# Two-layer transformer trunk with delta-rule mixing, sparse attention and feed-forward

A Trainium2 kernel in Tile, and a series of changes to it. Each change is traced through the code, then its result is given.

`trunk` keeps the activations as eight `xt` tiles of 128 channels by 512 tokens and runs two layers, each a mixing block (`layer`) followed by a feed-forward block (`ffn`). Weights arrive by DMA, are split into high and low parts by ScalarE and mostly VectorE, and are multiplied three ways into PSUM by TensorE. The generator `ada` builds the modulation columns `mods` and `na` from `ada_w` and `scol`; the opening runs four halves of it, and the rest is pulled as `side` between pieces of other work. Tiles come from tagged pools with fixed slot counts, such as one slot for each of `ab0` to `ab2` and two banks for each PSUM tag. The framework derives semaphores and slot releases from the order in which the code reads and writes each tile.

## The inputs

The reference program's inputs, by name, type and shape:

~~~text
x: float32 [1, 512, 1024]
c: float32 [1, 1024]
norm_mix: float32 [2, 1024]
norm_ffn: float32 [2, 1024]
ada_w: float32 [2, 1024, 6144]
ada_b: float32 [2, 6144]
w_in: float32 [2, 1024, 3220]
attn_sinks: float32 [2, 4]
cmp_k_w1: float32 [2, 2048, 256]
cmp_k_w2: float32 [2, 256, 64]
cmp_v_w1: float32 [2, 2048, 256]
cmp_v_w2: float32 [2, 256, 64]
cmp_pe_k: float32 [2, 32, 64]
cmp_pe_v: float32 [2, 32, 64]
gdn_conv_w: float32 [2, 4, 1536]
gdn_A_log: float32 [2, 4]
gdn_dt_bias: float32 [2, 4]
gdn_norm: float32 [2, 128]
w_out: float32 [2, 1024, 1024]
w_gate_up: float32 [2, 1024, 5632]
w_down: float32 [2, 2816, 1024]
final_norm: float32 [1024]
~~~

## The kernel

This version passes the check below. Parts that the changes do not touch are left out, as marked.

~~~python
from contextlib import ExitStack, contextmanager, nullcontext
import numpy as np
import concourse.bass as bass
import concourse.tile as tile
from concourse import mybir
F32 = mybir.dt.float32
F32R = mybir.dt.float32r
AF = mybir.ActivationFunctionType
OP = mybir.AluOpType
AX = mybir.AxisListType
PSUM = bass.MemoryType.PSUM
D = 1024
S = 512
DEPTH = 2
NK = 8
NB = 4
NH = 4
HD = 64
CD = 128
D_FF = 2816
NF = D_FF // 128
NCMP = 31
CMPW = 32
EPS = 1e-6
NEG = -1e30
SCALE = HD ** -0.5
AQ, AK, AV, BQ, BKC, BKS, BVS, BKW, BVW, CQKV, CZ, CAB = (
    0, 256, 384, 512, 768, 896, 960, 1024, 1088, 1164, 2700, 3212)
BASE = {'ST': 'VGVV',
# ... lines 30 to 115 left out
KS = [{'fh': 1,
# ... lines 117 to 168 left out
KN = {}
def stage(i):
    KN.clear()
    KN.update(BASE)
    KN.update(KS[i])
def _consts():
# ... lines 175 to 177 left out
    i = np.arange(128)[None, :]
    parts["ident"] = (i == j).astype(f)
    parts["one"] = np.ones((128, 1), f)
    parts["inc"] = (j <= i).astype(f)
# ... lines 182 to 188 left out
    prev = np.where(i > j, f(0), f(NEG)).astype(f)
    parts["mfull"] = np.concatenate([np.zeros((128, 384), f), diag], axis=1)
    parts["mband"] = np.concatenate([prev, diag], axis=1)
    n = np.arange(NCMP)[None, None, :]
    t = (np.arange(NB) * 128)[None, :, None] + np.arange(128)[:, None, None]
# ... lines 194 to 199 left out
    low = (j % 32 >= 16).astype(f)
    parts["half"] = np.concatenate([1 - low, low], axis=1)
    parts["corner"] = low * (np.arange(32)[None, :] < 16).astype(f)
    parts["cos"] = np.concatenate([cos] * 4, axis=0)
    parts["sin"] = np.concatenate([-sin, sin, -sin, sin], axis=0)
    parts["eye16"] = np.broadcast_to(np.eye(16, dtype=f).reshape(1, 256), (128, 256))
    at, cols = {}, 0
    for name, a in parts.items():
        at[name] = (cols, a.shape[1])
        cols += a.shape[1]
    return np.ascontiguousarray(np.concatenate(list(parts.values()), axis=1)), at
CONSTS, CONST_AT = _consts()
def trunk(ctx, tc, I, out, dbg=None):
    stage(0)
    nc = tc.nc
    V, A, G, T = nc.vector, nc.scalar, nc.gpsimd, nc.tensor
    dbg = dbg or {}
    cp = ctx.enter_context(tc.tile_pool(name="cp", bufs=1))
    xp = ctx.enter_context(tc.tile_pool(name="xp", bufs=1))
    b8 = ctx.enter_context(tc.tile_pool(name="b8", bufs=1))
    wr = ctx.enter_context(tc.tile_pool(name="wr", bufs=2))
    wp = ctx.enter_context(tc.tile_pool(name="wp", bufs=2))
    c8 = ctx.enter_context(tc.tile_pool(name="c8", bufs=1))
    ab = ctx.enter_context(tc.tile_pool(name="ab", bufs=1))
    s2 = ctx.enter_context(tc.tile_pool(name="s2", bufs=16))
    sm = ctx.enter_context(tc.tile_pool(name="sm", bufs=1))
    ps = ctx.enter_context(tc.tile_pool(name="ps", bufs=3, space=PSUM))
    BANKS = dict(mm=2, gd=2, tp=2, po=2)
    def P(tag, name):
        return ps.tile([128, 512], F32, tag=tag, name=name, bufs=BANKS[tag])
    SLOTS = {n: KN[n] for n in ('u', 'g', 'vn', 'st', 'pt')}
    SLOT_OF = dict(ssq="st", vn="vn", st="st", ptt="pt", ee="pt")
    for n in ("gsq", "dt", "td", "pq", "p64", "osq", "kd"):
        SLOT_OF[n] = "g"
    def S2(name, dt=F32):
        tag = SLOT_OF.get(name, "u")
        return s2.tile([128, 512], dt, tag=tag, name=name, bufs=SLOTS[tag])
    def B8(tag, name, shape=(128, 4, 512), dt=F32):
        n = int(np.prod(shape[1:]))
        t = b8.tile([128, 2048], dt, tag=tag, name=name)
        t = t[:, :n]
        if len(shape) == 3:
            t = t.rearrange("p (a b) -> p a b", a=shape[1])
        return t
    AB3 = ("ab0", "ab1", "ab2")
    turns = {}
    def AB(name, shape=(128, 1024), dt=F32, tag=None, tags=AB3):
        if tag is None:
            turns[tags] = turns.get(tags, -1) + 1
            tag = tags[turns[tags] % len(tags)]
        pool = c8 if tag == "kvx" else ab
        t = pool.tile([128, 1024], dt, tag=tag, name=name)
        return t.rearrange("p (a b) -> p a b", a=shape[1]) if len(shape) == 3 else t
    def small(name, n, bufs=2):
        return sm.tile([128, n], F32, tag=name, name=name, bufs=bufs)
    E = dict(V=V, G=G, A=A, T=T)
    marks = []
    @contextmanager
    def behind(on=True):
        with ExitStack() as e:
            for i in marks if on else ():
                e.enter_context(tc.issue_after(i.ins))
            yield
    def prio(name):
        o = KN["p_" + name]
        return tc.high_priority(offset=o) if o else nullcontext()
    def mm(o, l, r, start=True, stop=True):
        return T.matmul(o, l, r, start=start, stop=stop)
    def cpy(e, o, i):
        if e == 'A':
            A.activation(o, i, AF.Copy)
        else:
            E[e].tensor_copy(o, i)
    def view4(t):
        return t.rearrange("p (a b) -> p a b", a=4)
    cst = cp.tile([128, CONST_AT["eye16"][0]], F32, name="cst")
    def const(name):
        a, n = CONST_AT[name]
        return cst[:, a:a + n]
    ident = const("ident")
    nv = 113
    vrow = [S2(f"vrow{l}") for l in range(DEPTH)]
    vcol = [cp.tile([128, nv], F32, name=f"vcol{l}") for l in range(DEPTH)]
    mods = [cp.tile([128, 48], F32, name=f"mods{l}") for l in range(DEPTH)]
    na = [cp.tile([128, 8], F32, name=f"na{i}") for i in range(2 * DEPTH)]
    hsc = cp.tile([128, DEPTH, 12], F32, name="hsc")
    mhalf = cp.tile([128, 16], F32, name="mhalf")
    onesd = cp.tile([128, 2], F32, name="onesd")
    scol = cp.tile([128, 8], F32, name="scol")
    cst_ = [cp.tile([128, 128], F32, name=f"cs{j}") for j in range(2)]
    xws = [cp.tile([128, 2, 4, 32], F32, name=f"xw{j}") for j in range(2)]
    kc = cp.tile([128, 64], F32, name="kc")
    vcb = cp.tile([128, 2, 128], F32, name="vcb")
    for t in cst_ + xws + [kc, vcb]:
        G.memset(t, 0.0)
    def rows(ap, n):
        return ap.rearrange("(r c) -> r c", c=128)[:n]
    def load_vrows(l):
        v = vrow[l]
        nc.sync.dma_start(v[0:8, :128], rows(I["norm_mix"][l], 8))
        nc.sync.dma_start(v[8:16, :128], rows(I["norm_ffn"][l], 8))
        nc.sync.dma_start(v[16:64, :128], rows(I["ada_b"][l], 48))
        nc.sync.dma_start(v[64:112, :128], I["gdn_conv_w"][l].rearrange("w (r c) -> (w r) c", c=128))
        nc.sync.dma_start(v[112:113, :128], rows(I["gdn_norm"][l], 1))
    xin = [B8(f"q{2 + j}", f"xin{j}", (128, 2, 1024)) for j in range(2)]
    crow = S2("crow")
    def load_x(j):
        nc.sync.dma_start(xin[j], I["x"][0, 256 * j:256 * j + 256].rearrange("(b p) c -> p b c", p=128))
    def load_ident():
        nc.sync.dma_start(cst[:, 0:128], I["consts"][:, 0:128])
    def load_c():
        nc.sync.dma_start(crow[0:8, :128], rows(I["c"][0], 8))
    def turn_c():
        p = P("tp", "pv")
        T.transpose(p[:, :8], crow[0:8, :128], ident[0:8, 0:8])
        A.activation(scol, p[:, :8], AF.Silu)
    V.memset(mhalf, -0.5)
    V.memset(onesd, 1.0 / D)
    def turn_vrows(l, n=113):
        p = P("tp", "pv")
        T.transpose(p[:, :n], vrow[l][0:n, :128], ident[0:n, 0:n])
        V.tensor_copy(vcol[l][:, :n], p[:, :n])
    def first_vrows():
        load_vrows(0)
        turn_vrows(0)
    STEPS = dict(i=load_ident, c=load_c, x=lambda: load_x(0), y=lambda: load_x(1), t=turn_c, v=first_vrows)
    ORDER = ("icvtxy", "icxytv", "xicyt", "icxtvy", "xicytv", "icxyt", "icxty", "ixcyt")[KN["do"]]
    for q in ORDER:
        STEPS[q]()
    def ada_raw():
        return wr.tile([128, 4, 512], F32, tag="wraw", name="araw")
    def ada_raw2():
        return AB("araw2", (128, 2, 512))
    pend = [] if "v" in ORDER else [first_vrows]
    def ada(l, m, halves=(0, 1), tile_=ada_raw, eng=G):
        for half in halves:
            c0 = m * D + half * 512
            c = m * 8 + half * 4
            k = 0
            acc = None
            while k < NK:
                raw = tile_()
                nk = raw.shape[1]
                nc.sync.dma_start(raw, I["ada_w"][l, k * 128:(k + nk) * 128, c0:c0 + 512]
                                  .rearrange("(k p) c -> p k c", p=128))
                for kk in range(nk):
                    t = raw[:, kk]
                    if eng is T:
                        if k == 0:
                            acc = P("gd", "prow")
                        mm(acc[0:1], scol[:, k:k + 1], t, start=(k == 0), stop=(k == NK - 1))
                        k += 1
                        continue
                    if tile_ is ada_raw:
                        if k == 0:
                            acc = S2("acc")
                        o = acc
                    else:
                        o = t
                    if eng is V and k:
                        V.scalar_tensor_tensor(o, t, scol[:, k:k + 1], acc, op0=OP.mult, op1=OP.add)
                    elif eng is V:
                        V.tensor_scalar(o, t, scol[:, 0:1], None, op0=OP.mult)
                    elif k:
                        A.activation(t, t, AF.Copy, scale=scol[:, k:k + 1])
                        G.tensor_tensor(o, t, acc, op=OP.add)
                    else:
                        A.activation(o, t, AF.Copy, scale=scol[:, 0:1])
                    acc = o
                    k += 1
                if pend:
                    pend.pop()()
                yield
            p = P("tp", "pada")
            if eng is T:
                row = S2("arow")[0:1]
                A.activation(row, acc[0:1], AF.Copy)
                for j in range(4):
                    mm(p[:, j:j + 1], row[:, j * 128:j * 128 + 128], ident[0:1, 0:1])
                V.tensor_add(mods[l][:, c:c + 4], p[:, 0:4], vcol[l][:, 16 + c:20 + c])
            else:
                for j in range(4):
                    T.transpose(p[:, j * 128:j * 128 + 128], acc[:, j * 128:j * 128 + 128], ident)
                V.tensor_reduce(mods[l][:, c:c + 4], view4(p), axis=AX.X, op=OP.add)
                V.tensor_add(mods[l][:, c:c + 4], mods[l][:, c:c + 4], vcol[l][:, 16 + c:20 + c])
            if m in (1, 4):
                i = 2 * l + (m == 4)
                g = (0 if m == 1 else 8) + half * 4
                V.scalar_tensor_tensor(na[i][:, half * 4:half * 4 + 4], mods[l][:, c:c + 4], 1.0, vcol[l][:, g:g + 4],
                                       op0=OP.add, op1=OP.mult)
    def run(g):
        for _ in g:
            pass
    HALF = (slice(0, 256), slice(256, 512), slice(0, 512))
    class Norm:
        def __init__(self, a, b, tags):
            self.a, self.b, self.tags = a, b, tags
            self.last = [None] * 3
            self.h = None
            self.pre, self.ssq = None, S2("ssq")
        def add(self, k, sl=slice(0, 512), eng=V):
            if k == 0:
                A.activation(self.ssq[:, sl], xt[k][:, sl], AF.Square)
                return
            sq = S2("sq")
            A.activation(sq[:, sl], xt[k][:, sl], AF.Square)
            eng.tensor_tensor(self.ssq[:, sl], self.ssq[:, sl], sq[:, sl], op=OP.add)
        def stat(self, i, bank=None):
            with prio("stat"):
                p = P("tp", "pstat")
                for b in range(2):
                    mm(p[:, b:b + 1], self.ssq[:, i * 256 + b * 128:i * 256 + b * 128 + 128], onesd[:, 0:1])
                ms = small("ms", 2)
                V.tensor_scalar(ms, p[:, 0:2], EPS, None, op0=OP.add)
                rs = small("rs", 2)
                G.tensor_tensor(rs, ms, mhalf[:, 0:2], op=OP.pow)
                pb = P("po", "pbc")[:, 0:256] if bank is None else bank[:, HALF[i]]
                for b in range(2):
                    mm(pb[:, b * 128:b * 128 + 128], rs[:, b:b + 1].to_broadcast([128, 128]), ident)
                return pb
        def finish(self, i):
# ... lines 421 to 437 left out
        def parts(self):
            return tuple([self.h[2 * (k // 4) + n][:, k % 4] for k in range(NK)] for n in (0, 1))
    MIX, FFN = ("h0", "h1", "q2", "q3"), ("h0", "h1", "h2", "h3")
    class Last:
        def add(self, k, sl, eng):
            pass
    def norm_mix(l):
        return Norm(na[2 * l], mods[l][:, 0:8], MIX)
    def norm_ffn(l):
        return Norm(na[2 * l + 1], mods[l][:, 24:32], FFN)
    xt = [xp.tile([128, 512], F32, name=f"x{k}") for k in range(NK)]
    for k in range(NK):
        p = P("mm", "px")
        for b in range(NB):
            T.transpose(p[:, b * 128:b * 128 + 128], xin[b // 2][:, b % 2, k * 128:k * 128 + 128], ident)
        A.activation(xt[k], p, AF.Copy)
    first = iter([(b8, t) for t in ("h0", "h1", "q0", "q1")] + [(c8, t) for t in ("ck", "cq", "cv", "cz")])
    def first_raw():
        pool, tag = next(first)
        return pool.tile([128, 4, 512], F32, tag=tag, name="araw")
    def vt_weights(l, eng=G):
        wt = [[], []]
        tl = [(B8("h2", "wth", (128, 7, 276), F32R), B8("h3", "wtl", (128, 7, 276), F32R)),
              (S2("wth7", F32R)[:, :276].unsqueeze(1), S2("wtl7", F32R)[:, :276].unsqueeze(1))]
        for k0, nk in ((0, 3), (3, 3), (6, 2)):
            raw = AB("rawt")[:, :nk * 276].rearrange("p (k c) -> p k c", k=nk)
            for c0, n, o in ((AV, 128, 0), (BVS, 64, 128), (BVW, 76, 192), (CAB, 8, 268)):
                nc.sync.dma_start(raw[:, :, o:o + n], I["w_in"][l, 128 * k0:128 * (k0 + nk), c0:c0 + n]
                                  .rearrange("(k p) c -> p k c", p=128))
            for i, q in ((0, slice(k0, min(k0 + nk, 7))), (1, slice(0, 1)))[:1 + (k0 == 6)]:
                hi, lo = (t[:, q] for t in tl[i])
                n = hi.shape[1]
                src = raw[:, i:i + n]
                A.activation(hi, src, AF.Copy)
                eng.tensor_tensor(lo, src, hi.bitcast(F32), op=OP.subtract)
                for k in range(n):
                    wt[0].append(hi[:, k])
                    wt[1].append(lo[:, k])
        return wt
    norm = norm_mix(0)
# ... lines 478 to 481 left out
    if KN['fo'] >= 2:
        norm.pre.append(bank)
    fin = [norm.finish(i) for i in range(2)] if KN['fo'] < 2 else [norm.finish(2)]
    for n, (half, m) in enumerate(((0, 1), (0, 0), (1, 0), (1, 1))):
        if n == KN["rt"]:
            vt = vt_weights(0, E[KN["wl"]])
        if n == 2 and KN["fo"] in (1, 3):
            for f in fin:
                for _ in range(5):
                    next(f)
        run(ada(0, m, (half,), first_raw, E[KN["ST"][n]]))
    for f in fin:
        run(f)
    marks.extend(norm.last)
    def raw_piece(w, r0, nk, c0, n):
        raw = wr.tile([128, 2048], F32, tag="wraw", name="wraw")
        v = raw[:, :nk * n].rearrange("p (k c) -> p k c", k=nk)
        nc.sync.dma_start(v, w[r0:r0 + 128 * nk, c0:c0 + n].rearrange("(k p) c -> p k c", p=128))
        return v
    def split(src, to=None, eng=V):
        with prio("split"):
            nk, n = src.shape[1], src.shape[2]
            if to is not None:
                hi, lo = to
            else:
                hi, lo = (wp.tile([128, 1024], F32R, tag=t, name=t)[:, :nk * n].rearrange("p (k c) -> p k c", k=nk)
                          for t in ("whi", "wlo"))
            A.activation(hi, src, AF.Copy)
            eng.tensor_tensor(lo, src, hi.bitcast(F32), op=OP.subtract)
            return hi, lo
    def product(p, w, r, c0=0, sl=slice(0, 512)):
        (wh, wl), (rh, rl) = w, r
        n = len(rh)
        for k in range(n):
            a, b = wh[:, k, c0:c0 + 128], wl[:, k, c0:c0 + 128]
            mm(p[:, sl], a, rh[k][:, sl], start=(k == 0), stop=False)
            mm(p[:, sl], a, rl[k][:, sl], start=False, stop=False)
            mm(p[:, sl], b, rh[k][:, sl], start=False, stop=(k == n - 1))
    def update(m, p, g, norm_, sl=slice(0, 512)):
        with prio("upd"):
            V.scalar_tensor_tensor(xt[m][:, sl], p[:, sl], g, xt[m][:, sl], op0=OP.mult, op1=OP.add)
            if norm_ is not None:
                norm_.add(m, sl, E[KN['sse' if m < NK - 1 else 'ssl']])
    def late():
        nc.sync.dma_start(cst[:, 128:], I["consts"][:, 128:CONST_AT["eye16"][0]])
        for l in range(DEPTH):
            for n, name in enumerate(("attn_sinks", "gdn_A_log", "gdn_dt_bias")):
                src = I[name]
                nc.sync.dma_start(hsc[:, l, 4 * n:4 * n + 4], bass.AP(
                    tensor=src.tensor, offset=src.offset + 4 * l, ap=[[0, 128], [1, 4]]))
        A.activation(hsc[:, :, 4:8], hsc[:, :, 4:8], AF.Exp)
        load_vrows(1)
        turn_vrows(1, 113)
    def halves(ms, tile_, then, n):
        for m in ms:
            tile_(0, m)
        after = then(0)
        for j, m in enumerate(ms):
            tile_(1, m)
            for _ in range(n if j else 1):
                next(after, None)
        run(after)
        run(then(1))
    def resident(i, k, n):
        t = c8.tile([128, 2, k, n], F32R, tag=("ck", "cq", "cv", "cz")[i], name="wres")
        return t[:, 0], t[:, 1]
    def layer(l, side, norm, vt):
        w_in = I["w_in"][l]
        vc, md = vcol[l], mods[l]
        def feed(n=KN['feed']):
            for _ in range(n):
                next(side, None)
        h = norm.parts()
        wt = vt if vt is not None else vt_weights(l)
        ck_raw = raw_piece(w_in, 0, NK, CQKV + 512, 256)
        if l == 0 and KN["lt"] == 0:
            late()
        vtok = c8.tile([128, NB, 256], F32, tag="vtok", name="vtok")
        gt = small("gt", 80, 1).rearrange("p (b c) -> p b c", b=4)
        for b in range(NB):
            p = P("gd" if l == 0 and KN["pv"] and b > 1 else "mm", "pvt")[:, 0:276]
            bs = slice(b * 128, b * 128 + 128)
            for k in range(NK):
                mm(p, h[0][k][:, bs], wt[0][k], start=(k == 0), stop=False)
                mm(p, h[0][k][:, bs], wt[1][k], start=False, stop=False)
# ... lines 567 to 612 left out
        p = P("tp", "ppe")
        T.transpose(p[:, 0:32], pe[0:32], ident[0:32, 0:32])
        pet = small("pet", 32, 1)
        V.tensor_copy(pet, p[:, 0:32])
        ckv = {n: c8.tile([128, NH, S], F32, tag=n, name=n) for n in ("ck", "cq", "cv", "cz")}
        def conv(p, n, hd):
            with prio("conv"):
                ti = {"cq": 0, "ck": 4, "cv": 8}[n] + hd
                cw = [vc[:, 64 + 12 * w + ti:65 + 12 * w + ti] for w in range(4)]
                acc = S2("cacc")
                A.activation(acc, p, AF.Identity, scale=cw[3])
                for s in (1, 2, 3):
                    V.scalar_tensor_tensor(acc[:, s:], p[:, :S - s], cw[3 - s], acc[:, s:], op0=OP.mult, op1=OP.add)
                if n != "cv":
                    A.activation(ckv[n][:, hd], acc, AF.Silu)
                    return
                A.activation(acc, acc, AF.Silu)
                p = P("gd", "pt")
                for c in range(NB):
                    T.transpose(p[:, c * 128:c * 128 + 128], acc[:, c * 128:c * 128 + 128], ident)
                V.tensor_tensor(ckv[n][:, :, hd * 128:hd * 128 + 128], view4(p),
                                beta[:, :, hd:hd + 1].to_broadcast([128, 4, 128]), op=OP.mult)
        def pair(c0, then, first=None):
            raw = raw_piece(w_in, 0, NK, c0, 256) if first is None else first
            for j in range(2):
                to = j and first is not None and KN["sp"] >> l & 1
                to = [AB("wsp", (128, 8, 128), F32R, q) for q in ("ab3", "kvx")] if to else None
                with behind(l == 0 and c0 == CQKV + 768 and KN["ga"] & 1):
                    w = split(raw[:, :, j * 128:j * 128 + 128], to, E[KN["w0"]] if l == 0 and first is not None else V)
                p = P("mm" if first is None else "gd" if l else KN["cp"], "pj")
                for sl in HALF[2:] if first is None or (l == 0 and KN['fh']) else HALF[:2]:
                    product(p, w, h, 0, sl)
# ... lines 645 to 647 left out
        def convs(n, off):
            for j in range(2):
                pair(CQKV + off + 256 * j, lambda p, i: conv(p, n, 2 * j + i), ck_raw if (n, j) == ("ck", 0) else None)
        convs("ck", 512)
        convs("cq", 0)
        ck, cq, cv, cz = ckv["ck"], ckv["cq"], ckv["cv"], ckv["cz"]
        ss = small("ss", 32, 1)
        def turn(src, c):
            p = P("gd", "pt")
            for hd in range(NH):
                T.transpose(p[:, hd * 128:hd * 128 + 128], src[:, hd, c * 128:c * 128 + 128], ident)
            return p
        def sumsq(p, dst, junk):
            A.activation(junk if len(p.shape) == 2 else view4(junk), p, AF.Square)
            V.tensor_reduce(dst, view4(junk), axis=AX.X, op=OP.add)
        for c in range(NB):
            p = turn(ck, c)
# ... lines 665 to 683 left out
        with prio("dec"):
            at = B8("q1", "at", (128, 16, 128))
            qk = B8("h2", "qk", (128, 16, 128))
            for c in range(NB):
# ... lines 688 to 692 left out
                dt_ = S2("dt")
                V.tensor_tensor(view4(dt_), view4(p), const("mband")[:, 0:128].unsqueeze(1).to_broadcast([128, 4, 128]), op=OP.add)
                for hd in range(NH):
                    i = 4 * c + hd
# ... lines 697 to 699 left out
                for hd in range(NH):
                    i = 4 * c + hd
                    mm(p[:, hd * 128:hd * 128 + 128], bneg[:, i:i + 1].to_broadcast([128, 128]), ident)
                ee = S2("ee")
                V.tensor_tensor(ee, p, dt_, op=OP.mult)
                E[KN['dtI']].tensor_tensor(view4(dt_), view4(dt_), ident.unsqueeze(1).to_broadcast([128, 4, 128]), op=OP.add)
                for src, dst, f in ((ck, at, ee), (cq, qk, dt_)):
                    p = P("gd", "pkk")
# ... lines 708 to 714 left out
        def czs():
            for j in range(2):
                pair(CZ + 256 * j, lambda p, i, j=j: A.activation(cz[:, 2 * j + i], p, AF.Silu))
        if KN["czp"] == 0:
            czs()
        with prio("inv"):
# ... lines 721 to 731 left out
            nc.sync.dma_start(lane[:, 768:1024], I["consts"][:, CONST_AT["eye16"][0]:])
            m0, m1 = (const("half")[:, n:n + 1] for n in range(2))
            V.tensor_scalar(a16, al[:, :, 0:16], m0, None, op0=OP.mult)
            V.scalar_tensor_tensor(a16, al[:, :, 16:32], m1, a16, op0=OP.mult, op1=OP.add)
# ... lines 736 to 798 left out
        def gdn_out(c):
            with prio("gout"):
# ... lines 801 to 810 left out
                for hd in range(NH):
                    T.transpose(p[:, hd * 128:hd * 128 + 128], ot[:, hd], ident)
                V.scalar_tensor_tensor(view4(j), view4(p), vc[:, 112:113], cz[:, :, cs], op0=OP.mult, op1=OP.mult)
                A.activation(och[:, :, cs], view4(j), AF.Copy)
# ... lines 815 to 873 left out
        def rope(p, dst):
            with prio("rope"):
                w = S2("sw")
                for r in range(4):
                    cpy(KN['ros'], w[32 * r:32 * r + 32], p[32 * (r ^ 1):32 * (r ^ 1) + 32])
                V.tensor_tensor(dst, p, const("cos"), op=OP.mult)
                E[KN["roM"]].tensor_tensor(w, w, const("sin"), op=OP.mult)
                V.tensor_add(dst, dst, w)
        def stack_q(src, half, dst):
            with prio("stk"):
                a, b = (slice(0, 64), slice(64, 128)) if half == 0 else (slice(64, 128), slice(0, 64))
                A.activation(dst[a], src[a], AF.Copy)
                V.tensor_tensor(dst[b], src[a], dst[a].bitcast(F32), op=OP.subtract)
        def stack_k(src, half, hi, lo):
            with prio("stk"):
                a = slice(64 * half, 64 * half + 64)
                for b in (slice(0, 64), slice(64, 128)):
                    A.activation(hi[b], src[a], AF.Copy)
                for b in (slice(0, 64), slice(64, 128)):
                    V.tensor_tensor(lo[b], src[a], hi[a].bitcast(F32), op=OP.subtract)
        aq, bq, bqr = (AB(n, (128, 2, 512), tag=t) for n, t in zip(("aq", "bq", "bqr"), AB3))
        kvx = AB("kvx", (128, 2, 512), tag="kvx")
        ksw = c8.tile([128, 512], F32, tag="ksw", name="ksw")
        akd = AB("akd", (128, 2, 512), tag="ab3")
        def single(view, then):
            w = split(view)
            p = P("mm", "pj")
            product(p, w, h)
            then(p)
        def shifted(p):
            for j in range(2):
                src = p[64 * j:64 * j + 64]
                A.activation(kvx[0:64, j], src, AF.Copy)
                A.activation(kvx[64:128, j, 0:S - 1], src[:, 1:S], AF.Copy)
        def both(p, j):
            A.activation(bq[:, j], p, AF.Copy)
            rope(p, bqr[:, j])
        def rope_k(p):
            t = S2("kr")
            rope(p, t)
            for j in range(2):
                for b in range(2):
                    A.activation(akd[64 * b:64 * b + 64, j], t[64 * j:64 * j + 64], AF.Copy)
        w2 = c8.tile([128, 2, 3, 64], F32, tag="w2", name="w2")
# ... lines 918 to 920 left out
        def squeeze(piece):
            with prio("sq"):
                raw = wr.tile([128, 2, 4, 256], F32, tag="wraw", name="craw")
# ... lines 924 to 937 left out
        raw2 = wr.tile([128, 2048], F32, tag="wraw", name="wraw")[:, :1024].rearrange("p (k c) -> p k c", k=8)
        V.tensor_copy(raw2[:, :, 0:64], raw[:, :, 128:192])
        nc.sync.dma_start(raw2[:, :, 64:128], w_in[:, BKW:BKW + 64].rearrange("(k p) c -> p k c", p=128))
        single(raw2, lambda p: rope(p, ksw))
        squeeze(0)
        single(raw_piece(w_in, 0, NK, AK, 128), rope_k)
        squeeze(1)
        def rope_q(p, j):
            rope(p, aq[:, j])
            squeeze(2 + j)
# ... lines 948 to 973 left out
        def weights_t(pts, nkb):
            with prio("wts"):
                p, t = P("tp", "ppt"), S2("ptt")
                res = []
                for pt in pts:
                    o = len(res) * nkb
                    for kb in range(nkb):
                        T.transpose(p[:, (o + kb) * 128:(o + kb) * 128 + 128], pt[:, kb * 128:kb * 128 + 128], ident)
                    res.append(t[:, o * 128:(o + nkb) * 128])
                n = len(pts) * nkb * 128
                cpy(KN['pte'], t[:, :n], p[:, :n])
                return res
# ... lines 986 to 1021 left out
        def emit_o(po, j0, qb):
            with prio("eo"):
                v = po[:, 0:256].rearrange("p (a b) -> p a b", a=2)
                o = (slice(None), slice(j0, j0 + 2), slice(qb * 128, qb * 128 + 128))
                A.activation(abh[o], v, AF.Copy)
                E[KN['labl']].tensor_tensor(abl[o], v, abh[o].bitcast(F32), op=OP.subtract)
        def mix_values(po, pts, nkb, val, start, stop):
            for j2 in range(2):
                two = pts[2 * j2:2 * j2 + 2]
                pt = weights_t(two, nkb) if nkb <= 2 else weights_t(two[:1], nkb) + weights_t(two[1:], nkb)
                for j in range(nkb):
                    for i in range(2):
                        mm(po[64 * i:64 * i + 64, 128 * j2:128 * j2 + 128], val(j, 2 * j2 + i),
                           pt[i][:, j * 128:j * 128 + 128],
                           start=(start and j2 == 0 and j == 0), stop=(stop and j2 == 1 and j == nkb - 1))
        bqs, bks, abh, abl = (B8(t, n, dt=F32R) for t, n in zip(MIX, ("bqs", "bks", "abh", "abl")))
        sink = hsc[:, l, 0:4]
        def score_a(p, hd, qs, ks):
            b = slice(64 * (hd % 2), 64 * (hd % 2) + 64)
            mm(p, aq[b, hd // 2, qs], akd[b, hd // 2, ks])
        for qb in KN["qa"]:
            with prio("aA"):
                k0 = max(qb - 1, 0)
                pts = attend(score_a, False, KN['oa'], qb, k0, const("mband"), None, sink)
                po = P("po", "poa")
                mix_values(po, pts, qb + 1 - k0, lambda j, hd: vtok[:, k0 + j, 64 * (hd // 2):64 * (hd // 2) + 64], True, True)
                emit_o(po, 0, qb)
        for hd in range(NH):
# ... lines 1050 to 1054 left out
        for qb in KN["qb"]:
            qs_ = slice(qb * 128, qb * 128 + 128)
            with prio("bc"):
# ... lines 1058 to 1064 left out
                mx, lsum = small("mx", 4, 4), small("lsum", 4, 4)
                V.tensor_reduce(mx, t4, axis=AX.X, op=OP.max)
                nm = small("nm", 4, 4)
                V.tensor_scalar(nm, mx, -SCALE, None, op0=OP.mult)
                for hd in range(NH):
                    A.activation(t4[:, hd], t4[:, hd], AF.Exp, bias=nm[:, hd:hd + 1], scale=SCALE)
                V.tensor_tensor(t4, t4, cvd[:, qb].unsqueeze(1).to_broadcast([128, 4, NCMP]), op=OP.mult)
                V.tensor_reduce(lsum, t4, axis=AX.X, op=OP.add)
                V.tensor_scalar(lsum, lsum, 1e-30, None, op0=OP.max)
                V.reciprocal(lsum, lsum)
# ... lines 1075 to 1080 left out
            with prio("aB"):
                for br in KN['brs']:
                    def score_b(p, hd, qs, ks):
                        mm(p, bqs[:, hd, qs], bks[:, 2 * br, ks], stop=False)
                        mm(p, bqs[:, hd, qs], bks[:, 2 * br + 1, ks], start=False)
                    pts = attend(score_b, True, (0, 1, 2, 3), qb, 0, const("mfull"), sg[:, qb, 4 + 4 * br:8 + 4 * br])
                    mix_values(po, pts, qb + 1, lambda j, hd: vtok[:, j, 128 + 64 * br:192 + 64 * br], False, br == KN['brs'][1])
            emit_o(po, 2, qb)
        w_out = I["w_out"][l]
        def columns(r0, to=lambda i: None, eng=lambda i: E[KN['lc']]):
            for c0 in range(0, D, 512):
                raw = raw_piece(w_out, r0, 4, c0, 512)
                for c1 in range(0, 512, 256):
                    i = (c0 + c1) // 256
                    yield i, split(raw[:, :, c1:c1 + 256], to(i), eng(i))
        r = [[t[:, j] for j in range(4)] for t in (och, ocl)]
        for i, w in columns(512):
# ... lines 1098 to 1105 left out
        late_w = []
        for i, w in columns(0, lambda i: resident(i, 4, 256) if i > 1 else None, lambda i: E[KN['lres' if i > 1 else 'lab']]):
            if i > 1:
                late_w.append(w)
                continue
            for j in range(2):
# ... lines 1112 to 1115 left out
        def last_tiles(i, m):
            p = P(KN["pw"][m % 2], "pw")
            product(p, late_w[m // 2 - 2], r2, m % 2 * 128, HALF[i])
            update(m, p, md[:, 16 + m:17 + m], norm, HALF[i])
        halves(range(4, NK), last_tiles, norm.finish, KN['n1'][l])
        return norm
    def ffn(l, side, norm, following, then):
        md = mods[l]
        h = norm.parts()
        wg, wd = I["w_gate_up"][l], I["w_down"][l]
        def spare(n):
            return [AB("wsp", (128, 8, 128), F32R, f"ab{2 * n + q}") for q in range(2)]
        for g in range(6):
# ... lines 1129 to 1155 left out
                    raw = raw_piece(wd, f0 * 128, nt, c0, 512)
                    for c1 in range(0, 512, 256):
                        w = split(raw[:, :, c1:c1 + 256])
                        for c2 in (0, 128):
                            m = (c0 + c1 + c2) // 128
                            p = P(KN["pdt"][c2 // 128], "pd")
                            product(p, w, r, c2)
                            update(m, p, md[:, 40 + m:41 + m], None)
                    for _ in range(KN['f1']):
                        next(side, None)
                continue
            run(side)
            norm = following()
            w = []
            for c0 in range(0, D, 512):
                raw = raw_piece(wd, f0 * 128, nt, c0, 512)
                for c1 in range(0, 512, 256):
                    w.append(split(raw[:, :, c1:c1 + 256], resident(len(w), 4, 256)))
            def last_tiles(i, m):
                p = P(("po", "tp", "mm", "gd")[m % 4], "pd")
                product(p, w[m // 2], r, m % 2 * 128, HALF[i])
                update(m, p, md[:, 40 + m:41 + m], norm, HALF[i])
            halves(range(NK), last_tiles, lambda i: then(norm, i), KN['n2'][l])
        return norm
    def chain(*gens):
        for g in gens:
            yield from g
    def last(norm, i):
        if i == 0:
            fn = norm.fn = AB("fn", tag="ab3")
            src = I["final_norm"]
            nc.sync.dma_start(fn, bass.AP(tensor=src.tensor, offset=src.offset, ap=[[0, 128], [1, 1024]]))
        fn = norm.fn
        for b in range(2 * i, 2 * i + 2):
            yield
            p2 = [P("mm", "pf"), P("gd", "pf")]
            for k in range(NK):
                T.transpose(p2[k // 4][:, 128 * (k % 4):128 * (k % 4) + 128], xt[k][:, b * 128:b * 128 + 128], ident)
            s = small("fs", 2)
            for n in range(2):
                j = S2("fsq")
                if n and KN['tail'] % 2:
                    V.tensor_copy(j, p2[n])
                    V.tensor_tensor_reduce(j, j, j, 1.0, 0.0, OP.mult, OP.add, s[:, n:n + 1])
                else:
                    A.activation(j, p2[n], AF.Square, accum_out=s[:, n:n + 1])
            r = small("fr", 1)
            V.tensor_add(r, s[:, 0:1], s[:, 1:2])
            V.tensor_scalar(r, r, 1.0 / D, EPS, op0=OP.mult, op1=OP.add)
            G.tensor_tensor(r, r, mhalf[:, 0:1], op=OP.pow)
            o = AB("of")
            for n in range(2):
                cs = slice(512 * n, 512 * n + 512)
                if n and b % 2 and KN['tail'] >= 2:
                    A.activation(o[:, cs], p2[n], AF.Identity, scale=r[:, 0:1])
                    G.tensor_tensor(o[:, cs], o[:, cs], fn[:, cs], op=OP.mult)
                else:
                    V.scalar_tensor_tensor(o[:, cs], p2[n], r[:, 0:1], fn[:, cs], op0=OP.mult, op1=OP.mult)
                nc.sync.dma_start(out[0, b * 128:b * 128 + 128, cs], o[:, cs])
    for l in range(DEPTH):
        stage(2 * l)
        side = chain(*[ada(0, m, tile_=ada_raw2, eng=E[e]) for m, e in (zip(KN['m0'], KN['e0']) if l == 0 else ())])
        norm = layer(l, side, norm, None if l else vt)
        run(side)
        stage(2 * l + 1)
        if l < DEPTH - 1:
            side = chain(*[ada(1, m, tile_=ada_raw2, eng=E[e]) for m, e in zip(KN['m1'], KN['e1'])])
            norm = ffn(l, side, norm, lambda: norm_mix(l + 1), Norm.finish)
            run(side)
        else:
            ffn(l, iter(()), norm, Last, last)
_INS = ["x", "c", "norm_mix", "norm_ffn", "ada_w", "ada_b", "w_in", "attn_sinks", "cmp_k_w1", "cmp_k_w2", "cmp_v_w1",
        "cmp_v_w2", "cmp_pe_k", "cmp_pe_v", "gdn_conv_w", "gdn_A_log", "gdn_dt_bias", "gdn_norm", "w_out",
        "w_gate_up", "w_down", "final_norm"]
def kernel(**inputs):
# ... lines 1231 to 1234 left out
    for name in _INS:
        a = np.ascontiguousarray(inputs[name])
        arrays[f"in_{name}_dram"] = a
        aps[name] = nc.dram_tensor(f"in_{name}_dram", a.shape, mybir.dt.from_np(a.dtype), kind="ExternalInput").ap()
    arrays["consts_dram"] = CONSTS
    aps["consts"] = nc.dram_tensor("consts_dram", CONSTS.shape, F32, kind="ExternalInput").ap()
    out = nc.dram_tensor("out_0_dram", (1, S, D), F32, kind="ExternalOutput").ap()
# ... lines 1242 to 1246 left out
~~~

## The check

Each version is built for the chip and then run in the instruction-level simulator with its race detector on. The run must end, and the outputs must be finite and agree with the reference within bounds. A version can fail by a data race (a PSUM bank conflict among them), a semaphore race, a deadlock, NaN or inf, wrong values, a read of memory that it has not written, or a refusal by the build. The simulator fills memory that was never written with NaN and refuses most reads of bytes that still belong to an earlier tile. Tile gives a tile its slot at its first write; tiles of one tag take their slots in the order in which the code first writes them, while other ready work may be reordered; a deadlock over slots is found when the kernel is built.

## Change 1, to the kernel above

~~~diff
--- before.py
+++ after.py
@@ -315,6 +315,8 @@
         A.activation(scol, p[:, :8], AF.Silu)
     V.memset(mhalf, -0.5)
     V.memset(onesd, 1.0 / D)
+    ones = cp.tile([128, 1], F32, name="ones")
+    V.memset(ones, 1.0)
     def turn_vrows(l, n=113):
         p = P("tp", "pv")
         T.transpose(p[:, :n], vrow[l][0:n, :128], ident[0:n, 0:n])
@@ -331,6 +333,10 @@
     def ada_raw2():
         return AB("araw2", (128, 2, 512))
     pend = [] if "v" in ORDER else [first_vrows]
+    owed = []
+    def settle():
+        while owed:
+            owed.pop(0)()
     def ada(l, m, halves=(0, 1), tile_=ada_raw, eng=G):
         for half in halves:
             c0 = m * D + half * 512
@@ -369,7 +375,11 @@
                     k += 1
                 if pend:
                     pend.pop()()
+                if k == 2 * nk:
+                    settle()
                 yield
+            owed.append(lambda half=half, c=c, acc=acc: turn_mods(l, m, half, c, acc, eng))
+    def turn_mods(l, m, half, c, acc, eng):
             p = P("tp", "pada")
             if eng is T:
                 row = S2("arow")[0:1]
@@ -379,9 +389,8 @@
                 V.tensor_add(mods[l][:, c:c + 4], p[:, 0:4], vcol[l][:, 16 + c:20 + c])
             else:
                 for j in range(4):
-                    T.transpose(p[:, j * 128:j * 128 + 128], acc[:, j * 128:j * 128 + 128], ident)
-                V.tensor_reduce(mods[l][:, c:c + 4], view4(p), axis=AX.X, op=OP.add)
-                V.tensor_add(mods[l][:, c:c + 4], mods[l][:, c:c + 4], vcol[l][:, 16 + c:20 + c])
+                    mm(p[:, j:j + 1], acc[:, j * 128:j * 128 + 128], ones)
+                V.tensor_add(mods[l][:, c:c + 4], p[:, 0:4], vcol[l][:, 16 + c:20 + c])
             if m in (1, 4):
                 i = 2 * l + (m == 4)
                 g = (0 if m == 1 else 8) + half * 4
@@ -390,6 +399,7 @@
     def run(g):
         for _ in g:
             pass
+        settle()
     HALF = (slice(0, 256), slice(256, 512), slice(0, 512))
     class Norm:
         def __init__(self, a, b, tags):
@@ -536,6 +546,7 @@
         for m in ms:
             tile_(0, m)
         after = then(0)
+        settle()
         for j, m in enumerate(ms):
             tile_(1, m)
             for _ in range(n if j else 1):
@@ -1180,6 +1191,7 @@
     def chain(*gens):
         for g in gens:
             yield from g
+        settle()
     def last(norm, i):
         if i == 0:
             fn = norm.fn = AB("fn", tag="ab3")
~~~

The change defers the end of each `ada` half to `turn_mods`, adds `settle` calls in `ada`, `run`, `halves` and `chain`, and replaces transposes and a reduction with matmuls against `ones`. Two things are to be checked: whether a `settle` writes each column of `mods` and `na` before its first reader, and whether the four matmuls leave the full partition sums of `acc` in `p[:, 0:4]`.

Each opening half is consumed by its own `run`, whose closing `settle()` emits `turn_mods` before any later step of `fin`. In `side` a half has four `araw2` tiles; its closure runs when the next half reaches `k == 4`, before the third tile asks for the tag `acc` sits in. The last half's closure runs in the pull that ends `chain`. Yields stay at four a half, so that pull is the one that ends `side` in the kernel above, and `owed` is then empty. `ffn` calls `run(side)` before `following()`.

A matmul gives `lhsT.T @ rhs` (the Trainium skill, "TensorE: Matmul & The Clock Gate"). With a 128 by 128 slice of `acc` and `ones` of 128 by 1, column `j` receives each channel's sum over all 128 partitions. Every call has `start=True`, which clears a bank's written bits and not its data (the Trainium skill, "PSUM — Partial Sum Buffer"). One matmul completes each column, so all four sums stand when `V.tensor_add` reads `p[:, 0:4]`.

Verdict: it passes the check.

Result: the version passed the check.

## Change 2, on top of change 1

~~~diff
--- before.py
+++ after.py
@@ -399,7 +399,6 @@
     def run(g):
         for _ in g:
             pass
-        settle()
     HALF = (slice(0, 256), slice(256, 512), slice(0, 512))
     class Norm:
         def __init__(self, a, b, tags):
~~~

The change removes the `settle()` at the end of `run`, leaving the calls in `ada`, `halves` and `chain` to empty `owed`. Two things are to be checked: whether the last of the four opening halves has its `mods` and `na` columns written before `finish` reads them, and whether each earlier opening half is settled before any step of `fin` that uses its columns.

An opening half uses two `first_raw` tiles with `nk` of 4, so `k == 2 * nk` holds at its second tile, before its own closure is appended. Each half thus settles only the one in front of it. The fourth, `(1, 1)`, is appended as its generator ends, and `run` now stops there. The next `settle()` comes from the second `araw2` tile of `side`, inside `layer`. `run(f)` stands earlier in the code, so `na[0]` columns 4 to 7 have no writer ahead of `finish`.

The second opening half, `(0, 0)`, writes `mods[0]` columns 0 to 3, and its closure is called at `k == 8` of the third. The branch `if n == 2 and KN["fo"] in (1, 3):` stands before that third `run` and takes five steps of each generator in `fin`. `norm_mix(0)` gave those generators `mods[0][:, 0:8]` as their shift. With this interleaving they read `mods[0]` unwritten, in front of the `na[0]` fault; without it the `na[0]` read remains. Either way a later write cannot be ordered before an earlier read, and uninitialised SBUF is used.

Verdict: it reads memory that it has not written, or goes out of bounds.

Result: the version read memory that it had not written, or went out of bounds.

~~~text
RuntimeError: Attempt to read data for sbuf tensor mods0_90 (id: 11) accessed memory that's uninitialized
~~~

## Change 3, on top of change 1

~~~diff
--- before.py
+++ after.py
@@ -375,11 +375,7 @@
                     k += 1
                 if pend:
                     pend.pop()()
-                if k == 2 * nk:
-                    settle()
                 yield
-            owed.append(lambda half=half, c=c, acc=acc: turn_mods(l, m, half, c, acc, eng))
-    def turn_mods(l, m, half, c, acc, eng):
             p = P("tp", "pada")
             if eng is T:
                 row = S2("arow")[0:1]
@@ -1191,7 +1187,6 @@
     def chain(*gens):
         for g in gens:
             yield from g
-        settle()
     def last(norm, i):
         if i == 0:
             fn = norm.fn = AB("fn", tag="ab3")
~~~

The change puts the body of `turn_mods` back inline at the end of each half in `ada`, keeps the matmuls against `ones`, and drops the `settle()` calls in `ada` and `chain`. Two things are to be checked: whether every `mods` and `na` column is written before its readers with nothing appended to `owed`, and whether the four matmuls into one bank of `p` leave each column's full sum intact.

The lines from `p = P("tp", "pada")` on stand in the body of `for half in halves:`, behind the `while` loop. Nothing appends to `owed`, so `settle()` in `run` and `halves` finds it empty. Each opening `run` exhausts a one-half generator, which emits its `mods` columns, and `na` for `m` of 1, before the loop's next entry, the first two before the `fin` steps at `n == 2`. In `side`, the pull after a half's fourth yield emits its columns before the next half's first `araw2` tile, and the pull that ends the generator emits the last. These are the pulls of the kernel above, and no `acc` stays unread while a later tile wants its slot.

`mm` defaults to `start=True, stop=True`, and each of the four calls writes one column, contracting all 128 partitions of its `acc` slice with `ones`. The Trainium skill's "PSUM — Partial Sum Buffer" says a starting matmul clears written bits over the bank and leaves the data. No column is accumulated into twice, so column `j` keeps its full sum, and `V.tensor_add` reads four finished columns and adds `vcol`.

Verdict: it passes the check.

Result: the version passed the check.
